# A change to a kernel

A Trainium2 kernel in raw Bass. Each change is traced through the code before it is run; then its result is given, and at the end why.

## The inputs

From the reference program:

~~~python
D_MODEL = 1024
BATCH = 1
SEQ = 512
DEPTH = 1
D_MIX = D_MODEL
SB_HEADS = 8
SB_HEAD_DIM = 64
SB_WIDTH = SB_HEADS * SB_HEAD_DIM
RW_HEADS = 8
RW_HEAD_DIM = 64
RW_WIDTH = RW_HEADS * RW_HEAD_DIM
LORA_W = 64
LORA_A = 64
LORA_G = 128
RW_IN = 3 * RW_WIDTH + LORA_W + LORA_A + LORA_G
SB_IN = 3 * SB_WIDTH
N_IN = SB_IN + RW_IN
Q_BLOCK = 128
N_GROUPS = 4
EXPERTS_PER_GROUP = 8
N_EXPERTS = N_GROUPS * EXPERTS_PER_GROUP
TOP_K_IN_GROUP = 2
D_EXPERT = 256
RMS_EPS = 1e-6
GN_EPS = 64e-5
HEAD_DIM = 64
A_Q_HEADS = 8
A_KV_HEADS = 2
A_WINDOW = 128
B_GROUPS = ((128, 1), (512, 4), (2048, 16))
B_HEADS_PER_GROUP = 8
A_WIDTH = A_Q_HEADS * HEAD_DIM
B_WIDTH = B_HEADS_PER_GROUP * HEAD_DIM
N_BRANCHES = 2
N_BUCKETS = 32
MAX_DISTANCE = 1024
REL_HEADS = A_Q_HEADS + len(B_GROUPS) * B_HEADS_PER_GROUP
IN_WIDTH = sum(PROJ_SIZES)
EPS = 1e-6
NEG_INF = -1e30
_drawn_inputs = setup_inputs
def setup_inputs(seed=0):
    out = dict(first_inputs(seed))
    for name, value in second_inputs(seed + 1).items():
        if name != "x":
            out[name + "_2"] = value
    return out
def setup_inputs(seed=0):
    import zlib
    import numpy as np
    out = dict(_drawn_inputs(seed))
    spreads = {}
    factors = {'sb_out_g': 3.172,
     'rw_w2': 4.104,
     'rw_a0': 3.041,
     'rw_k_k': 3.72,
     'rw_k_a': 4.116,
     'rw_ln_w': 3.579,
     'rw_ln_b': 4.055,
     'router_grp_b': 6.473,
     'router_exp_b': 5.078,
     'final_norm_g': 2.838,
     'norm_gain_2': 8.0,
     'q_norm_a_2': 8.0,
     'k_norm_a_2': 8.0,
     'q_norm_b_2': 8.0,
     'k_norm_b_2': 8.0,
     'sink_a_2': 8.0,
     'b_merge_2': 8.0}
    for name, (base, spread) in spreads.items():
        noise = np.random.default_rng([zlib.crc32(name.encode()), seed]).standard_normal(out[name].shape)
        drawn = base * np.exp(spread * noise) if base else spread * noise
        out[name] = jnp.asarray(drawn.astype(out[name].dtype))
    for name, factor in factors.items():
        out[name] = (out[name] * factor).astype(out[name].dtype)
    return out
~~~

## The kernel

This version passes the check below. Parts that the changes do not touch are left out, as marked.

~~~python
from contextlib import ExitStack
import numpy as np
import concourse.bass as bass
from concourse import mybir
F32 = mybir.dt.float32
F32R = mybir.dt.float32r
I32 = mybir.dt.int32
ALU = mybir.AluOpType
ACT = mybir.ActivationFunctionType
AX_X = mybir.AxisListType.X
P = 128
S = 512
TT = S // P
D = 1024
KC = D // P
NH = 8
HD = 64
HW = NH * HD
# ... lines 19 to 27 left out
CH = 64
NC = S // CH
LEVELS = 6
NG, EPG = 4, 8
NE = NG * EPG
NL = NG + NE
DE = 256
CAP = 64
NB = 6
FRESH = 3
GB, YB = 3, 3
# ... lines 39 to 49 left out
class Scope:
# ... lines 51 to 61 left out
    def sb(self, name, shape, dt=F32):
        return self.stack.enter_context(self.nc.sbuf_tensor(name, shape, dt))
    def sb_right(self, name, shape, dt=F32):
        return self.stack.enter_context(self.nc.sbuf_tensor(name, shape, dt, side="right"))
    def ps(self, name, n=512):
        return self.stack.enter_context(self.nc.psum_tensor(name, [P, n], F32))
    def sem(self, name):
        self.own.append(self.nc.alloc_semaphore(name))
        return self.own[-1]
# ... lines 71 to 112 left out
        self.A, self.const, self.bank = A, const, bank
        self.rows = s.sb("param_rows", [P, P])
        self.loaded, self.padded, self.turned, self.copied, self.made = (
            s.sem(n) for n in ("params_loaded", "param_rows_padded", "params_turned", "params_copied", "constants_made"))
    def load(self, sp, first, last):
        A, rows = self.A, self.rows
# ... lines 119 to 129 left out
        const, ident = self.const, self.const["ident"]
# ... lines 131 to 153 left out
        const, par = self.const, self.const["par"]
# ... lines 155 to 164 left out
        self.src, self.scale, self.gain, self.dst, self.const, self.banks = src, scale, gain, dst, const, banks
# ... lines 166 to 194 left out
def project_first(nc, A, xnT, um, qk, v, const, wts):
# ... lines 196 to 198 left out
    with Scope(nc) as s:
        shifted = s.sb("shifted", [P, 2, S])
# ... lines 201 to 209 left out
        ready = s.sem("u_tile_ready")
# ... lines 211 to 218 left out
        with nc.Block() as block:
# ... lines 220 to 273 left out
            def _(act):
# ... lines 275 to 293 left out
                for j in range(RT):
# ... lines 295 to 299 left out
                    act.activation(shifted[:, j % 2, 1:S], banks[j % NBANK][:, 0:S - 1], ACT.Copy,
                                   scale=par_col(const, mu + j)).then_inc(sh, 1)
                for j in range(2 * FT):
# ... lines 303 to 306 left out
                    act.activation(qk[:, j, :], banks[n % NBANK][:, :], ACT.Copy,
                                   scale=HD ** -0.5 if j < FT else 1.0).then_inc(qk_st, 1)
# ... lines 309 to 354 left out
        both = [s.sb(f"{self.tag}_{n}", [P, 2, KC, self.unit], F32R) for n in ("high", "low")]
# ... lines 356 to 387 left out
def normalize_heads(nc, const, tiles, tag):
    with Scope(nc) as s:
# ... lines 390 to 398 left out
        with nc.Block() as block:
# ... lines 400 to 424 left out
            def _(dve):
                for j in range(n):
                    src, gain, dst = tiles[j]
# ... lines 428 to 430 left out
def stick_breaking(nc, const, qk, v, mixT):
# ... lines 432 to 434 left out
    with Scope(nc) as outer, Scope(nc) as s:
# ... lines 436 to 462 left out
        with nc.Block() as block:
# ... lines 464 to 541 left out
            def _(act):
# ... lines 543 to 552 left out
                def weights(h):
# ... lines 554 to 723 left out
def rwkv_chunks(nc, const, um, R, scratch):
    G = 2 * TT
    vT = um[:, 2 * FT:3 * FT, :]
    with Scope(nc) as s:
# ... lines 728 to 752 left out
        with nc.Block() as block:
            @block.tensor
            def _(pe):
                def scores(f):
# ... lines 757 to 760 left out
                    for r in range(2):
                        if f % 2:
                            pe.wait_ge(sc_st, 4 * (f - 1) + 2 * r + 2)
                        for p in (2 * r, 2 * r + 1):
                            for j, src in enumerate((R["bh"], R["kh"])):
                                for h, hs in halves:
                                    for odd in range(2):
                                        at = (p % 2) * 4 * CH + j * 2 * CH
# ... lines 769 to 829 left out
                def outputs(f):
# ... lines 831 to 833 left out
                    for g in range(G):
                        p, at = g // 2, (g // 2) * 2 * CH
# ... lines 836 to 841 left out
                def states(f):
# ... lines 843 to 846 left out
                    for g in range(G):
                        p, at = g // 2, (g // 2) * 2 * HD
# ... lines 849 to 876 left out
            def _(act):
# ... lines 878 to 889 left out
                def store_corrections(f):
                    bank = l_bank[1] if f % 2 else f_bank
                    for r in range(2):
                        act.wait_ge(gh_ready, 2 * f + r + 1)
                        act.activation(gh[:, f % 2, 4 * r:4 * r + 4, :, :].rearrange("p g k n -> p (g k n)"), bank[r][:, :], ACT.Copy,
                                       scale=-1.0).then_inc(gh_st, 1)
# ... lines 896 to 901 left out
                def store_states(f):
                    for h, hs in halves:
                        act.wait_ge(m_st, 2 * f + h + 1)
                        for p in range(TT):
                            c, at = 2 * p + h, p * 2 * HD + HD
                            ins = act.activation(R["mn"][:, NC * f + c, 1, :], s_bank[h][:, at:at + HD], ACT.Copy,
                                                 scale=R["step"][:, f, c:c + 1] if c < NC - 1 else 1.0)
# ... lines 909 to 980 left out
def rwkv_output(nc, const, R, mixT, next_w):
    with Scope(nc) as s:
# ... lines 983 to 997 left out
        with nc.Block() as block:
# ... lines 999 to 1066 left out
                        dve.tensor_tensor(mixT[:, FT + i, :], y, R["gate"][:, i, :], ALU.mult).then_inc(fin, 1)
            @block.scalar
            def _(act):
                act.preload_act_table_set("natural_log_exp_and_others")
                for i in range(FT):
# ... lines 1072 to 1078 left out
                    act.activation(rs[:, i % 2, :], v_bank[i % 2][:, :], ACT.Ln, scale=1.0 / HD, bias=const["gn_eps"][:, :]).then_inc(lg, 1)
                    act.wait_ge(lg, i + 1)
                    act.activation(rs[:, i % 2, :], rs[:, i % 2, :], ACT.Exp, scale=-0.5).then_inc(rstd, 1)
def out_projection(nc, const, wts, xT, h, tag, out=None, early=None):
    NU = len(wts.cols)
    with Scope(nc) as s:
# ... lines 1085 to 1092 left out
        head = None if early is None else Router(s, *early[0:2], const, h, xT, banks[4:6])
        x_high, x_low, ready, added, stored = (s.sem(f"{tag}_{n}") for n in ("x_high", "x_low", "ready", "added", "stored"))
        wts.used = lambda n: (ready, TT * (n + 1))
        with nc.Block() as block:
            @block.sync
            def _(sp):
# ... lines 1099 to 1104 left out
                if head:
# ... lines 1106 to 1108 left out
                    load_matrix(sp, A, M, "gate", 3, 3)
# ... lines 1110 to 1112 left out
                    sp.wait_ge(ready, TT * (NU - 1))
                    load_matrix(sp, A, M, "gate", 4, 4)
                    load_matrix(sp, A, M, "up", 4, 4)
                    sp.wait_ge(ready, TT * NU)
# ... lines 1117 to 1122 stand in the diff
                        cols = slice(u * UNIT, (u + 1) * UNIT)
                        sp.wait_ge(added, TT * (u + 1))
                        sp.dma_start(out.rearrange("(c p) d -> p c d", p=P)[:, :, cols], h[:, :, cols]).then_inc(stored, 16)
                    sp.wait_ge(stored, 16 * NU)
            @block.tensor
            def _(pe):
                for u in range(NU):
                    wts.wait(pe, u)
                    for k in range(KC):
                        if u == 0:
                            pe.wait_ge(x_low, k + 1)
                        for c in range(TT):
                            n = TT * u + c
                            if k == 0 and n >= nb:
                                pe.wait_ge(added, n - nb + 1)
# ... lines 1138 to 1141 left out
                            if k == KC - 1:
                                m.then_inc(ready, 1)
# ... lines 1144 to 1156 left out
            def _(act):
# ... lines 1158 to 1160 left out
                for k in range(KC):
                    act.activation(x[0][k], xT[:, k, :], ACT.Copy).then_inc(x_high, 1)
# ... lines 1163 to 1192 left out
class Router:
    MADE = 8
    def __init__(self, s, A, M, const, h, room, spare):
        self.A, self.M, self.const, self.h = A, M, const, h
        self.rank_bank, self.total_bank = spare
        self.lists = M["lists"]
        self.rows = room[:, :, :].rearrange("p k t -> p (k t)").rearrange("p (c d) -> p c d", c=TT)
# ... lines 1200 to 1202 left out
        self.lt, self.at = self.hT[0:NL, 0, :], self.hT[:, 1, :].rearrange("p (j n) -> p j n", j=2 * TT)
# ... lines 1204 to 1208 left out
        self.vals = s.sb("place_values", [P, 2, TT, 2])
# ... lines 1210 to 1213 left out
        self.hot = [s.sb(f"expert_hot{i}", [P, TT, EPG]) for i in range(2)]
        self.top = [s.sb(f"expert_top{i}", [P, TT]) for i in range(2)]
        self.full = s.sb("expert_full", [P, 2, TT, NG, EPG])
        self.both = s.sb("expert_both", [P, TT, NE])
# ... lines 1218 to 1220 left out
        self.loaded, self.turned, self.stored, self.scored, self.made = (
            s.sem("router_" + n) for n in ("loaded", "in_turned", "in_stored", "scored", "constants"))
        self.squared, self.rstd, self.lt_st, self.back, self.lg_st, self.scaled = (
# ... lines 1224 to 1226 left out
    def load(self, sp):
        A, loaded = self.A, self.loaded
# ... lines 1229 to 1231 left out
        sp.dma_start(self.b[:, NG:NL], A["router_exp_b"].broadcast_to([P, NE])).then_inc(loaded, 16)
        sp.dma_start(self.M["gain"][:, :], A["norm_ffn_g"].rearrange("l (p k) -> p (l k)", p=P)).then_inc(self.M["gain_in"], 16)
    def constants(self, pool):
        pool.iota(self.desc[:, :], [[-1, EPG]], base=EPG, channel_multiplier=0, allow_small_or_imprecise_dtypes=True).then_inc(self.made, 1)
# ... lines 1236 to 1242 stand in the diff
        u = k * P // UNIT
        if k:
            pe.wait_ge(self.stored, k)
        for c in range(TT):
            pe.wait_ge(added, TT * u + c + 1)
            m = pe.transpose(self.t_bank[:, c * P:(c + 1) * P], self.h[:, c, k * P:(k + 1) * P], self.const["ident"][:, :])
        m.then_inc(self.turned, 1)
    def store(self, act, k):
# ... lines 1251 to 1253 left out
        act.activation(self.hT[:, k % 2, :], self.t_bank[:, :], ACT.Copy, scale=par_col(self.const, PARAM_AT["norm_ffn_g"] + k)).then_inc(self.stored, 1)
# ... lines 1255 to 1259 left out
    def square(self, act, u, added):
        for c in range(TT):
            n = TT * u + c
            act.wait_ge(added, n + 1)
# ... lines 1264 to 1266 left out
    def scale(self, act):
        M = self.M
# ... lines 1269 to 1271 left out
        for c in range(TT):
            act.activation(self.rows[:, c, :], self.h[:, c, :], ACT.Copy, scale=self.rs[:, c:c + 1]).then_inc(self.scaled, 1)
        act.preload_act_table(ACT.Exp)
# ... lines 1275 to 1280 stand in the diff
            sp.dma_start(self.M["xn_dram"][c * P:(c + 1) * P, :], self.rows[:, c, :]).then_inc(self.M["xn_in"], 16)
    def turn_back(self, pe):
        pe.wait_ge(self.lt_st, 1)
        for c in range(TT):
            m = pe.transpose(self.t_bank[:, c * NL:(c + 1) * NL], self.lt[:, c * P:(c + 1) * P], self.const["ident"][0:NL, 0:NL])
        m.then_inc(self.back, 1)
    def rank(self, pe):
        both = self.both[:, :, :].rearrange("p c e -> p (c e)")
# ... lines 1289 to 1296 left out
    def finish(self, dve):
        rs, lg, rstd = self.rs, self.lg, self.rstd
        dve.wait_ge(self.squared, TT * (D // UNIT))
        dve.tensor_reduce(self.ss[:, :], self.part[:, :, :], AX_X, ALU.add).then_inc(rstd, 1)
        dve.wait_ge(rstd, 1)
        dve.tensor_scalar(self.ss[:, :], self.ss[:, :], 1.0 / D, EPS, ALU.mult, ALU.add).then_inc(rstd, 1)
# ... lines 1303 to 1307 left out
        dve.wait_ge(self.back, 1)
        dve.tensor_tensor(lg[:, :, :], self.t_bank[:, 0:TT * NL].rearrange("p (c n) -> p c n", c=TT),
                          rs[:, :].unsqueeze(2).to_broadcast([P, TT, NL]), ALU.mult).then_inc(self.lg_st, 1)
        dve.wait_ge(self.lg_st, 1)
        dve.tensor_tensor(lg[:, :, :], lg[:, :, :], self.b[:, :].unsqueeze(1).to_broadcast([P, TT, NL]), ALU.add).then_inc(self.lg_st, 1)
        dve.wait_ge(self.lg_st, 2)
    def choose(self, dve):
        M, lg, grp, sel, hot, top, full, t32 = self.M, self.lg, self.grp, self.sel, self.hot, self.top, self.full, self.t32
# ... lines 1316 to 1328 left out
        dve.wait_ge(self.made, self.MADE)
# ... lines 1330 to 1335 left out
        first_of_max(sel[:, :, :], top[1][:, :], self.t8[:, :, :], hot[1][:, :, :], EPG)
        for j in range(2):
            step(dve.tensor_tensor(full[:, j, :, :, :], of_group, hot[j][:, :, :].unsqueeze(2).to_broadcast([P, TT, NG, EPG]), ALU.mult))
# ... lines 1339 to 1342 left out
        marks = flat.rearrange("p j c e -> p (j c) e").unsqueeze(2).to_broadcast([P, 2 * TT, 2, NE])
        vals = self.vals[:, :, :, :].rearrange("p j c a -> p (j c) a").unsqueeze(3).to_broadcast([P, 2 * TT, 2, NE])
        step(dve.tensor_tensor(M["marks"][:, :, :, :], marks, vals, ALU.mult))
        dve.wait_ge(self.ranks, 1)
        rank = self.rank_bank[:, 0:TT * NE].rearrange("p (c e) -> p c e", c=TT)
        step(dve.tensor_tensor(t32[:, :, :, :], rank.unsqueeze(1).to_broadcast([P, 2, TT, NE]), flat, ALU.mult))
        step(dve.tensor_reduce(M["places"][:, :, :], t32[:, :, :, :], AX_X, ALU.add))
        self.lists.mark(dve, 0, self.at)
# ... lines 1351 to 1353 left out
        self.lists.store(dve, 0, self.t_bank)
        step(dve.tensor_reduce(self.rf[:, :], self.steps[:, :], AX_X, ALU.add))
        step(dve.tensor_copy(M["rounds"][:, 0:1], self.rf[:, :]))
# ... lines 1357 to 1367 stand in the diff
        dve.tensor_tensor(at, pl.unsqueeze(2).to_broadcast([P, 2 * TT, CAP]),
                          self.M["place_row"][:, :].unsqueeze(1).to_broadcast([P, 2 * TT, CAP]), ALU.is_equal).then_inc(self.marked, 1)
        dve.wait_ge(self.marked, n + 1)
        dve.tensor_scalar(pl, pl, -float(CAP), None, ALU.add).then_inc(self.less, 1)
        dve.wait_ge(self.less, n + 1)
# ... lines 1373 to 1394 stand in the diff
        pool.wait_ge(self.M["xn_in"], 16 * TT)
        pool.wait_ge(self.ready, 1)
        self.gather(pool, 0)
def load_matrix(sp, A, M, name, j, e):
    w = A["exp_w_" + name].rearrange("l e (p k) n -> p (l e) k n", p=P)
    done = M["down_in" if name == "down" else "weights_in"][j]
    sp.dma_start(M[name][j][:, :, :], w[:, bass.ds(e, 1), :, :].rearrange("p a k n -> p (a k) n")).then_inc(done, 16)
# ... lines 1402 to 1408 stand in the diff
        idx, xg, x_in = lists.idx, lists.xg, lists.x_in
        at = s.sb("at_place", [P, 2 * TT, CAP])
        a1 = s.sb("choice_sum", [P, TT])
        gval = s.sb("group_prob", [P, TT])
        xT = [s.sb(f"gathered_t{j}", [P, KC, CAP]) for j in range(2)]
        act_g = [s.sb(f"silu{j}", [P, DE]) for j in range(2)]
        hid_t = [s.sb(f"hidden_t{j}", [P, DE]) for j in range(2)]
        hid = [s.sb(f"hidden{j}", [P, FC, CAP]) for j in range(2)]
        y = [s.sb(f"expert_out{j}", [CAP, D]) for j in range(YB)]
        t_bank = [s.ps(f"gathered_ps{j}") for j in range(2)]
        g_bank = [s.ps(f"hidden_ps{j}") for j in range(2)]
        h_bank = [s.ps(f"hidden_turned_ps{j}") for j in range(2)]
        y_bank = [s.ps(f"expert_ps{j}") for j in range(2)]
        places_free, weighed = s.sem("places_free"), s.sem("choice_weights")
        turned, t_st = s.sem("gathered_turned"), s.sem("gathered_stored")
        gu, silu, mul_r = s.sem("gate_up_ready"), s.sem("silu_ready"), s.sem("hidden_multiplied")
        h_turned, hid_r, y_r = s.sem("hidden_turned"), s.sem("hidden_ready"), s.sem("expert_ready")
        y_lo, y_hi = s.sem("expert_low_stored"), s.sem("expert_high_stored")
        y_out = s.sems("expert_written", YB)
# ... lines 1428 to 1440 stand in the diff
        def rounds(eng):
            return eng.value_load(M["rounds"][0:1, 0:1], min_val=1, max_val=S // CAP)
        with nc.Block() as block:
            @block.sync
            def _(sp):
                last = rounds(sp)
                with sp.Fori(0, last) as rnd:
                    for e in range(NE - NB + 1):
                        if e < NE - NB:
                            sp.wait_ge(gu, rnd * NE + e + 1)
                            load_matrix(sp, A, M, "gate", e % NB, e + NB)
# ... lines 1452 to 1456 left out
                    sp.sem_inc(seen_sp)
                    with sp.If(rnd + 1 < last):
                        for j in range(NB):
                            load_expert(sp, A, M, j, j)
                sp.dma_start(M["second_w"], second_columns(A)[0][:, :, second_columns(A)[1][0]:second_columns(A)[1][0] + UNIT]).then_inc(const["second_w_in"], 16)
# ... lines 1462 to 1474 stand in the diff
                    for i in range(1, NE + LAG):
                        if i < NE:
                            if i >= GB:
                                pool.wait_ge(turned, rnd * NE + i - GB + 1)
                                pool.sem_inc(seen)
                            lists.gather(pool, i)
                        e = i - LAG
                        if e >= 0:
# ... lines 1483 to 1489 stand in the diff
                    pool.wait_ge(lists.ready, rnd + 2)
                    pool.sem_inc(seen)
                    lists.gather(pool, 0)
                pool.wait_ge(x_in[0], last * (16 * len(range(0, NE, GB))) + 16)
            @block.tensor
            def _(pe):
                def turn_tokens(rnd, e):
                    pe.wait_ge(x_in[e % GB], uses(rnd, e, GB) * 16 + 16)
                    pe.sem_inc(seen_pe)
                    cols = xg[e % GB][:, :].rearrange("c (p k) -> c k p", k=KC)
                    for k in range(KC):
                        x = pe.transpose(t_bank[e % 2][:, k * CAP:(k + 1) * CAP], cols[:, k, :], const["ident"][0:CAP, 0:CAP])
                    x.then_inc(turned, 1)
                def gate_and_up(rnd, e):
                    pe.wait_ge(w_in[e % NB], uses(rnd, e, NB) * 32 + 32)
                    pe.wait_ge(t_st, rnd * NE + e + 1)
                    for k in range(KC):
                        for a, w in enumerate((wg[e % NB], wu[e % NB])):
                            x = pe.matmul(g_bank[e % 2][a * CAP:(a + 1) * CAP, 0:DE], xT[e % 2][:, k, :], w[:, k, :],
                                          start=(k == 0), stop=(k == KC - 1))
                    x.then_inc(gu, 1)
                def turn_hidden(rnd, e):
                    pe.wait_ge(mul_r, rnd * NE + e + 1)
                    pe.sem_inc(seen_pe)
                    cols = hid_t[e % 2][:, :].rearrange("c (p f) -> c f p", f=FC)
                    for f in range(FC):
                        x = pe.transpose(h_bank[e % 2][:, f * CAP:(f + 1) * CAP], cols[CAP:P, f, :], const["ident"][CAP:P, CAP:P])
                    x.then_inc(h_turned, 1)
                def down(rnd, e):
                    pe.wait_ge(hid_r, rnd * NE + e + 1)
                    pe.wait_ge(d_in[e % NB], uses(rnd, e, NB) * 16 + 16)
                    pe.wait_ge(y_lo, rnd * NE + e + 1)
                    pe.wait_ge(y_hi, rnd * NE + e + 1)
                    for f in range(FC):
                        for half in range(2):
# ... lines 1525 to 1530 stand in the diff
                        if e + 1 < NE:
                            turn_tokens(rnd, e + 1)
                        gate_and_up(rnd, e)
                        if e:
# ... lines 1535 to 1541 stand in the diff
                act.sem_inc(y_hi)
                act.preload_act_table(ACT.Silu)
                def store_high(rnd, e):
# ... lines 1545 to 1553 stand in the diff
                        if e:
                            store_high(rnd, e - 1)
# ... lines 1556 to 1562 stand in the diff
                def square_gained(c):
                    act.wait_ge(gained, c + 1)
                    if c:
                        act.wait_ge(gsquared, c)
# ... lines 1567 to 1577 left out
            def _(dve):
                dve.sem_inc(y_lo)
                dve.sem_inc(y_lo)
                def store_low(rnd, e):
# ... lines 1582 to 1588 stand in the diff
                                      M["gain"][:, :].unsqueeze(2).to_broadcast([P, KC, CAP]), ALU.mult).then_inc(t_st, 1)
                def choice_weights():
                    dve.wait_ge(M["exps"], 2)
                    p2, w = M["second_exp"][:, :], M["weights"]
                    dve.tensor_reduce(gval[:, :], M["group_exp"][:, :, :], AX_X, ALU.add).then_inc(weighed, 1)
                    dve.tensor_scalar(a1[:, :], p2, 1.0, None, ALU.add).then_inc(weighed, 1)
                    dve.wait_ge(weighed, 2)
                    dve.reciprocal(gval[:, :], gval[:, :]).then_inc(weighed, 1)
                    dve.reciprocal(a1[:, :], a1[:, :]).then_inc(weighed, 1)
                    dve.wait_ge(weighed, 4)
                    dve.tensor_tensor(w[:, 0, :], gval[:, :], a1[:, :], ALU.mult).then_inc(weighed, 1)
# ... lines 1600 to 1606 stand in the diff
                    for e in range(NE):
                        if e + 1 < NE:
                            store_tokens(rnd, e + 1)
                        dve.wait_ge(silu, rnd * NE + e + 1)
                        dve.tensor_tensor(hid_t[e % 2][CAP:P, :], g_bank[e % 2][CAP:P, 0:DE],
                                          act_g[e % 2][CAP:P, :], ALU.mult).then_inc(mul_r, 1)
                        if e:
                            store_low(rnd, e - 1)
                        dve.wait_ge(h_turned, rnd * NE + e + 1)
# ... lines 1616 to 1636 stand in the diff
                dve.wait_ge(fin, 1)
                dve.reciprocal(inv[:, :], ss[0][:, :]).then_inc(fin, 1)
                dve.wait_ge(gsquared, TT)
                dve.wait_ge(fin, 2)
                dve.tensor_tensor(ss[1][:, :], ss[1][:, :], inv[:, :], ALU.mult).then_inc(fin, 1)
                dve.wait_ge(fin, 3)
                dve.tensor_scalar(ss[1][:, :], ss[1][:, :], 1.0 / D, EPS, ALU.mult, ALU.add).then_inc(fin, 1)
# ... lines 1644 to 1649 left out
BUCKETS = 32
SKEW = 16
COL = {"qa": 0, "ka": 512, "va": 640, "qb": 768, "kb": 2304, "vb": 3840, "ga": 5376, "gb": 5888, "mg": 6400}
class BiasRows:
    def __init__(self, s, A, const, room, bank):
        self.A, self.const, self.bank = A, const, bank
        self.hot = room[0:BUCKETS, 0:2 * 512].rearrange("p (a x) -> p a x", a=2)
        self.rel = room[0:BUCKETS, 2 * 512:2 * 512 + 4 * NH]
        self.tab = room[0:2 * NH, 3 * 512:5 * 512].rearrange("p (a x) -> p a x", a=2)
        self.loaded, self.ready, self.added, self.stored, self.gains = (
            s.sem("bias_" + n) for n in ("loaded", "ready", "added", "stored", "head_gains"))
    def load(self, sp):
        A, loaded = self.A, self.loaded
        sp.dma_start(self.hot, A["const_bucket_hot"][0:2].rearrange("g b x -> b g x")).then_inc(loaded, 16)
# ... lines 1664 to 1666 left out
    def pick(self, pe):
        pe.wait_ge(self.loaded, 64)
        for a in range(2):
            pe.matmul(self.bank[a][0:2 * NH, :], self.rel[:, 2 * a * NH:2 * (a + 1) * NH], self.hot[:, a, :],
                      start=True, stop=True).then_inc(self.ready, 1)
# ... lines 1672 to 1700 left out
def project_second(nc, A, const, hT, T, wts):
# ... lines 1702 to 1727 left out
    with Scope(nc) as s:
        sq, rs = (T["scratch"][:, i * 2 * S:(i + 1) * 2 * S].rearrange("p (b t) -> p b t", b=2) for i in range(2))
        sq_part = [s.sb(f"qk_sq_{n}", [P, b, S], F32R) for n, b in (("high", 2), ("low", 1))]
        bank = [s.ps(f"proj_ps{i}") for i in range(NBANK)]
# ... lines 1732 to 1735 left out
        ready = s.sem("projected")
# ... lines 1737 to 1739 left out
        squared, summed, logged, rstd, gained, qk_st = (s.sem("head_norm_" + n) for n in ("squared", "summed", "logged", "rstd", "gained", "stored"))
        with nc.Block() as block:
            @block.sync
            def _(sp):
                rows = T["v_dram"].rearrange("(c p) w -> p c w", p=P)
# ... lines 1745 to 1853 left out
            def _(dve):
# ... lines 1855 to 1862 left out
                for m, (u, *_) in enumerate(jobs):
# ... lines 1864 to 1868 left out
                    u, kind, x, dst, gain, perm = jobs[n]
# ... lines 1870 to 1875 left out
                    if kind == "ka":
                        for head in range(2):
                            at = slice(head * HD, (head + 1) * HD)
# ... lines 1879 to 1885 left out
def windowed_attention(nc, const, T, next_w):
    HU = 4
# ... lines 1888 to 1890 left out
    with Scope(nc) as s:
# ... lines 1892 to 1925 left out
        def part(g, i, q, h, what):
            if g == 0:
                return (nm, dn)[what][:, 2 * i + q, h:h + 1]
            dst, at = (T["y0"], T["y12"])[g - 1], HW + what * NH + HU * q + h
            return dst[:, i, at:at + 1]
        with nc.Block() as block:
# ... lines 1932 to 1945 left out
            def _(dve):
# ... lines 1947 to 1950 left out
                def bias(u, h):
# ... lines 1952 to 1963 left out
                    elif g == 1:
                        at = lo - (i * P - CH)
                        tile = T["band1"][:, head, at:at + w]
                    else:
                        at = lo - (i - 1) * P
# ... lines 1969 to 2008 left out
            def _(pe):
                def scores(n):
# ... lines 2011 to 2013 left out
                    rows = slice(i * P, (i + 1) * P)
# ... lines 2015 to 2018 left out
                    for k in range(2 if g == 2 else 1):
                        for odd in range(2):
                            at = slice(odd * HD, (odd + 1) * HD)
# ... lines 2022 to 2089 left out
class GroupMerge:
# ... lines 2091 to 2100 left out
    def exps(self, act):
# ... lines 2102 to 2104 left out
    def weigh(self, dve):
        n = [0]
        def step(ins):
            n[0] += 1
            ins.then_inc(self.st, 1)
            dve.wait_ge(self.st, n[0])
        m, e, d, y = self.m, self.e, self.d, self.y
        nm = [x[:, :, HW:HW + NH] for x in y]
        den = [x[:, :, HW + NH:HW + 2 * NH] for x in y]
        dve.wait_ge(self.loaded, 16)
        step(dve.tensor_tensor(m[:, :, :], nm[0], nm[1], ALU.min))
        step(dve.tensor_copy(d[0][:, :, :], den[0]))
        for j in range(2):
            step(dve.tensor_tensor(e[j][:, :, :], m[:, :, :], nm[j], ALU.subtract))
        for j in range(2):
            dve.wait_ge(self.exped, j + 1)
            step(dve.tensor_tensor(d[j][:, :, :], e[j][:, :, :], den[j], ALU.mult))
        step(dve.tensor_tensor(d[0][:, :, :], d[0][:, :, :], d[1][:, :, :], ALU.add))
        step(dve.reciprocal(d[0][:, :, :], d[0][:, :, :]))
        for j in range(2):
            step(dve.tensor_tensor(e[j][:, :, :], e[j][:, :, :], d[0][:, :, :], ALU.mult))
        for c in range(TT):
            for j in range(2):
                o = y[j][:, c, 0:HW].rearrange("p (h d) -> p h d", h=NH)
                step(dve.tensor_tensor(o, o, e[j][:, c, :].unsqueeze(2).to_broadcast([P, NH, HD]), ALU.mult))
            step(dve.tensor_tensor(y[0][:, c, 0:HW], y[0][:, c, 0:HW], y[1][:, c, 0:HW], ALU.add))
        assert n[0] == self.STEPS
# ... lines 2132 to 2139 left out
def gate_and_merge(nc, A, const, hT, T, merged, wts, next_w):
# ... lines 2141 to 2144 left out
    with Scope(nc) as s:
# ... lines 2146 to 2155 left out
        bank = [s.ps(f"gate_ps{i}") for i in range(NBANK)]
# ... lines 2157 to 2160 left out
        turned, t_st, ready, sig_r, gated, part = (
# ... lines 2162 to 2286 left out
def second_block(nc, A, const, out, keys):
    with Scope(nc) as b2:
# ... lines 2289 to 2291 left out
        T = {"ya": y_ab[:, 0:TT * HW].rearrange("p (c w) -> p c w", c=TT),
             "scratch": y_ab, "qk_a": None,
             "y0": y_ab[:, TT * HW:].rearrange("p (c w) -> p c w", c=TT),
             "part_dram": nc.dram_tensor("class_part_dram", (S, HW + 2 * NH), F32, kind="Internal").ap(),
             "v_dram": nc.dram_tensor("class_v_dram", (S, 2 * HW), F32, kind="Internal").ap(),
# ... lines 2297 to 2324 left out
def program(nc, A, out):
    Scope.ended = []
    with Scope(nc) as g:
        const = {"h": g.sb("h", [P, TT, D]), "ident": g.sb("ident", [P, P]), "par": g.sb("params", [P, N_PARAMS]),
                 "heads": g.sb("heads", [P, P]), "heads_exact": g.sb("heads_exact", [P, P], F32R),
                 "head_gains": g.sb("head_gains", [P, 4]), "sink": g.sb("sink", [P, NH]),
                 "bias_dram": nc.dram_tensor("bias_rows_dram", (4, NH, SKEW, 512), F32, kind="Internal").ap(),
# ... lines 2332 to 2339 left out
                      "ones": once.sb("ones", [P, P])})
        M = {"gate": [], "up": [], "down": [], "places": once.sb("places", [P, 2, TT]), "marks": once.sb("place_marks", [P, 2 * TT, 2, NE]),
             "place_row": once.sb("place_row", [P, CAP]), "gain": once.sb("ffn_gain", [P, KC]),
# ... lines 2343 to 2350 stand in the diff
        with Scope(nc) as moe:
            M["weights_in"] = moe.sems("gate_and_up_loaded", NB)
            M["down_in"] = moe.sems("down_loaded", NB)
            def place_experts(n):
                for j in range(len(M["gate"]), n):
                    M["gate"].append(moe.sb_right(f"w_gate{j}", [P, KC, DE]))
                    M["up"].append(moe.sb_right(f"w_up{j}", [P, KC, DE]))
                    M["down"].append(moe.sb_right(f"w_down{j}", [P, FC, D]))
            def place_shared():
                M["gate"].append(part[0].rearrange("p (k n) -> p k n", k=KC))
                M["up"].append(part[1].rearrange("p (k n) -> p k n", k=KC))
                M["down"].append(part[2].rearrange("p (f d) -> p f d", f=FC))
            with Scope(nc) as b1:
# ... lines 2364 to 2368 left out
                with Scope(nc) as mid:
# ... lines 2370 to 2381 left out
                    wts = SplitWeights(b1, "w_out", A["w_out"].rearrange("l (k p) n -> p (l k) n", p=P), list(range(0, D, UNIT)), UNIT, raw=raw)
                    with Scope(nc) as rw:
                        R = {"gate": part[2].rearrange("p (f t) -> p f t", f=FT), "bonus": rw.sb("bonus", [P, FT, S]),
# ... lines 2385 to 2396 left out
                with Scope(nc) as before:
                    parts = [[before.sb_right(f"w_out_{n}{i}", [P, KC, UNIT], F32R) for n in ("high", "low")]
                             + [before.sb_right(f"wo_x_high{i}", [P, KC // 2, S], F32R)] for i in range(2)]
                place_experts(NB)
                M["lists"] = Lists(moe, M)
# ... lines 2402 to 2408 stand in the diff
    def bucket(rel):
        half, exact = BUCKETS // 2, BUCKETS // 4
        n = np.abs(rel)
# ... lines 2412 to 2418 left out
    hot = np.stack([(bucket(r)[None, :] == np.arange(BUCKETS)[:, None]) for r in rels]).astype(np.float32)
    ok = [np.abs(band) <= 128, np.abs(band) <= 64, np.abs(apart) <= 64, apart % 4 == 0]
    window = np.stack([np.broadcast_to(np.where(o, 0.0, NEG), (NH, 512)) for o in ok]).astype(np.float32)
    return {"const_bucket_hot": np.ascontiguousarray(hot), "const_window": np.ascontiguousarray(window)}
# ... lines 2423 to 2426 left out
    arrays, A = {}, {}
# ... lines 2428 to 2430 left out
        A[name] = nc.dram_tensor(name + "_dram", a.shape, mybir.dt.from_np(a.dtype), kind="ExternalInput").ap()
# ... lines 2432 to 2435 left out
~~~

## The check

Each version is built for the chip and then run in the instruction-level simulator with its race detector on. The run must end, and the outputs must be finite and agree with the reference within bounds. A version can fail by a data race, a semaphore race, a deadlock, NaN or inf, wrong values, a read of memory that it has not written, or a refusal by the build. The simulator fills memory that was never written with NaN and refuses most reads of bytes that still belong to an earlier tile.

## Change 1, to the kernel above

~~~diff
--- before.py
+++ after.py
@@ -1117,6 +1117,7 @@
                     load_matrix(sp, A, M, "down", 4, 4)
                     head.store_rows(sp)
                     load_expert(sp, A, M, 5, 5)
+                    head.store_sums(sp)
                     sp.wait_ge(M["xn_in"], 16 * TT)
                 if out is not None:
                     for u in range(NU):
@@ -1236,7 +1237,7 @@
         pool.iota(self.steps[:, :], [[CAP, S // CAP]], base=0, channel_multiplier=0, allow_small_or_imprecise_dtypes=True).then_inc(self.made, 1)
         for j in range(2):
             pool.iota(self.vals[:, j, :, 0], [[P, TT]], base=-S, channel_multiplier=1, allow_small_or_imprecise_dtypes=True).then_inc(self.made, 1)
-            pool.iota(self.vals[:, j, :, 1], [[2 * P, TT]], base=j - 2 * S, channel_multiplier=2, allow_small_or_imprecise_dtypes=True).then_inc(self.made, 1)
+            pool.memset(self.vals[:, j, :, 1], 1.0).then_inc(self.made, 1)
         pool.iota(self.M["place_row"][:, :], [[1, CAP]], base=0, channel_multiplier=0, allow_small_or_imprecise_dtypes=True).then_inc(self.made, 1)
         pool.memset(self.M["rounds"][:, :], 0).then_inc(self.made, 1)
     def turn(self, pe, k, added):
@@ -1275,6 +1276,8 @@
         act.wait_ge(self.less, 2)
         act.activation(M["group_exp"][:, :, :], self.t4[:, :, :], ACT.Exp).then_inc(M["exps"], 1)
         act.activation(M["second_exp"][:, :], M["second_exp"][:, :], ACT.Exp).then_inc(M["exps"], 1)
+    def store_sums(self, sp):
+        sp.dma_start(self.M["sums_dram"].rearrange("(c p) d -> p c d", p=P), self.h[:, :, :]).then_inc(self.M["sums_in"], 16)
     def store_rows(self, sp):
         for c in range(TT):
             sp.wait_ge(self.scaled, c + 1)
@@ -1357,11 +1360,13 @@
 class Lists:
     def __init__(self, s, M):
         self.M = M
-        self.idx = s.sb_right("list_places", [CAP, NE, 2], I32)
-        self.offs, self.placed = s.sb_right("place_offsets", [CAP, 2, NE]), s.sb_right("placed", [CAP, 2, NE])
+        self.idx = s.sb_right("list_places", [CAP, NE], I32)
+        self.offs, self.placed = s.sb_right("place_offsets", [CAP, NE]), s.sb_right("placed", [CAP, NE])
+        self.weights = s.sb_right("list_weights", [P, NE])
         self.xg = [s.sb_right(f"gathered{j}", [CAP, D]) for j in range(GB)]
         self.marked, self.less, self.listed, self.shifted, self.ready = (
             s.sem("places_" + n) for n in ("marked", "less", "listed", "shifted", "stored"))
+        self.weighed, self.weights_in, self.back = s.sem("list_weights_ready"), s.sem("list_weights_stored"), s.sem("places_put_back")
         self.zeroed, self.offs_made, self.x_in = s.sem("gathered_zeroed"), s.sem("offsets_made"), s.sems("tokens_gathered", GB)
     def mark(self, dve, n, at):
         pl = self.M["places"][:, :, :].rearrange("p j c -> p (j c)")
@@ -1373,22 +1378,35 @@
     def product(self, pe, n, at, bank):
         pe.wait_ge(self.marked, n + 1)
         for jc in range(2 * TT):
-            x = pe.matmul(bank[0:CAP, 0:2 * NE], at[:, jc, :], self.M["marks"][:, jc, :, :].rearrange("p a e -> p (a e)"),
-                          start=(jc == 0), stop=(jc == 2 * TT - 1))
+            x = pe.matmul(bank[0:CAP, 0:NE], at[:, jc, :], self.M["marks"][:, jc, 0, :], start=(jc == 0), stop=(jc == 2 * TT - 1))
         x.then_inc(self.listed, 1)
+    def weigh(self, pe, n, at, bank):
+        pe.wait_ge(self.marked, n + 1)
+        for a in range(2):
+            for jc in range(2 * TT):
+                x = pe.matmul(bank[a * CAP:(a + 1) * CAP, NE:2 * NE], at[:, jc, :], self.M["marks"][:, jc, 1, :],
+                              start=(jc == 0), stop=(jc == 2 * TT - 1))
+        x.then_inc(self.weighed, 1)
+    def mark_first(self, dve, at):
+        pl = self.M["places"][:, :, :].rearrange("p j c -> p (j c)")
+        dve.tensor_scalar(pl, pl, float(CAP), None, ALU.add).then_inc(self.back, 1)
+        dve.wait_ge(self.back, 1)
+        self.mark(dve, 1, at)
     def store(self, dve, n, bank):
         dve.wait_ge(self.listed, n + 1)
         dve.wait_ge(self.offs_made, 1)
-        dve.tensor_tensor(self.placed[:, :, :], bank[0:CAP, 0:2 * NE].rearrange("p (a e) -> p a e", a=2), self.offs[:, :, :],
-                          ALU.add).then_inc(self.shifted, 1)
+        dve.tensor_tensor(self.placed[:, :], bank[0:CAP, 0:NE], self.offs[:, :], ALU.add).then_inc(self.shifted, 1)
         dve.wait_ge(self.shifted, n + 1)
-        dve.tensor_copy(self.idx[:, :, :].rearrange("p e a -> p a e"), self.placed[:, :, :]).then_inc(self.ready, 1)
+        dve.tensor_copy(self.idx[:, :], self.placed[:, :]).then_inc(self.ready, 1)
+    def store_weights(self, dve, n, bank):
+        dve.wait_ge(self.weighed, n + 1)
+        dve.tensor_copy(self.weights[:, :], bank[:, NE:2 * NE]).then_inc(self.weights_in, 1)
     def gather(self, pool, e):
         pool.indirect_dma_start(out=self.xg[e % GB][:, :], out_offset=None, in_=self.M["xn_dram"],
-                                in_offset=bass.IndirectOffsetOnAxis(ap=self.idx[:, e, 0:1], axis=0),
+                                in_offset=bass.IndirectOffsetOnAxis(ap=self.idx[:, e:e + 1], axis=0),
                                 bounds_check=S - 1, oob_is_err=False).then_inc(self.x_in[e % GB], 16)
     def first_gather(self, pool):
-        pool.iota(self.offs[:, :, :], [[S, 2], [0, NE]], base=S, channel_multiplier=0, allow_small_or_imprecise_dtypes=True).then_inc(self.offs_made, 1)
+        pool.iota(self.offs[:, :], [[0, NE]], base=S, channel_multiplier=0, allow_small_or_imprecise_dtypes=True).then_inc(self.offs_made, 1)
         for j in range(GB):
             pool.memset(self.xg[j][:, :], 0.0).then_inc(self.zeroed, 1)
         pool.wait_ge(self.zeroed, GB)
@@ -1402,7 +1420,7 @@
 def load_expert(sp, A, M, j, e):
     for name in ("gate", "up", "down"):
         load_matrix(sp, A, M, name, j, e)
-def experts(nc, A, const, h, xn_dram, y_dram, M):
+def experts(nc, A, const, h, M):
     with Scope(nc) as s:
         wg, wu, wd, w_in, d_in = M["gate"], M["up"], M["down"], M["weights_in"], M["down_in"]
         lists = M["lists"]
@@ -1428,13 +1446,12 @@
         seen, seen_sp, seen_pe = s.sem("waits_seen"), s.sem("slots_seen"), s.sem("gathers_seen")
         gain_in = s.sem("final_gain_loaded")
         fin_g = M["up"][5][:, :, :].rearrange("p k n -> p (k n)")[:, 0:D]
-        rows = y_dram[0:2 * S, :].rearrange("(c p k) d -> p c k d", p=P, k=2)
-        yg = [M["gate"][j][:, :, :].rearrange("p k n -> p (k n)").rearrange("p (a d) -> p a d", a=2) for j in (4, 5, 0, 2)]
+        rows = M["sums_dram"].rearrange("(c p) d -> p c d", p=P)
         sq = [M["up"][j][:, :, :].rearrange("p k n -> p (k n)")[:, 0:D] for j in (4, 0)]
         ss = [s.sb(f"fin_ss{i}", [P, TT]) for i in range(2)]
         inv = s.sb("fin_inverse", [P, TT])
         got = s.sems("rows_back", TT)
-        added, gained = s.sem("rows_added"), s.sem("fin_gained")
+        gained, marked = s.sem("fin_gained"), s.sem("choices_weighed")
         squared, gsquared, fin, root = s.sem("fin_squares"), s.sem("fin_gained_squares"), s.sem("fin_step"), s.sem("fin_root")
         def uses(rnd, e, n):
             return rnd * len(range(e % n, NE, n)) + e // n
@@ -1462,13 +1479,14 @@
                 sp.dma_start(fin_g, A["final_norm_g"].rearrange("(a d) -> a d", a=1).broadcast_to([P, D])).then_inc(gain_in, 16)
                 sp.wait_ge(places_free, last + 1)
                 for c in range(TT):
-                    sp.dma_start(yg[c], rows[:, c, :, :]).then_inc(got[c], 16)
+                    sp.dma_start(h[:, c, :], rows[:, c, :]).then_inc(got[c], 16)
             @block.gpsimd
             def _(pool):
-                def write_rows(places, e):
-                    return pool.indirect_dma_start(out=y_dram, out_offset=bass.IndirectOffsetOnAxis(ap=places, axis=0),
-                                                   in_=y[e % YB][:, :], in_offset=None, bounds_check=2 * S - 1,
-                                                   oob_is_err=False).then_inc(y_out[e % YB], 16)
+                def add_rows(e):
+                    return pool.indirect_dma_start(out=M["sums_dram"], out_offset=bass.IndirectOffsetOnAxis(ap=idx[:, e:e + 1], axis=0),
+                                                   in_=y[e % YB][:, :], in_offset=None, bounds_check=S - 1, oob_is_err=False,
+                                                   compute_op=ALU.add).then_inc(y_out[e % YB], 16)
+                pool.wait_ge(M["sums_in"], 16)
                 pool.sem_inc(places_free)
                 last = rounds(pool)
                 with pool.Fori(0, last) as rnd:
@@ -1483,7 +1501,10 @@
                             pool.wait_ge(y_lo, rnd * NE + e + 3)
                             pool.wait_ge(y_hi, rnd * NE + e + 3)
                             pool.sem_inc(seen)
-                            write_rows(idx[:, e, 1:2], e)
+                            if e:
+                                pool.wait_ge(y_out[(e - 1) % YB], uses(rnd, e - 1, YB) * 16 + 16)
+                                pool.sem_inc(seen)
+                            add_rows(e)
                     for j in range(YB):
                         pool.wait_ge(y_out[j], (rnd + 1) * (16 * len(range(j, NE, YB))))
                     pool.sem_inc(places_free)
@@ -1525,6 +1546,8 @@
                             x = pe.matmul(y_bank[e % 2][half * CAP:(half + 1) * CAP, :], hid[e % 2][:, f, :],
                                           wd[e % NB][:, f, half * 512:(half + 1) * 512], start=(f == 0), stop=(f == FC - 1))
                     x.then_inc(y_r, 1)
+                pe.wait_ge(marked, 1)
+                lists.weigh(pe, 1, at[:, :, :], h_bank[0])
                 with pe.Fori(0, rounds(pe)) as rnd:
                     turn_tokens(rnd, 0)
                     for e in range(NE):
@@ -1535,7 +1558,8 @@
                             down(rnd, e - 1)
                         turn_hidden(rnd, e)
                     down(rnd, NE - 1)
-                    lists.product(pe, rnd + 1, at[:, :, :], h_bank[0])
+                    lists.weigh(pe, rnd + 2, at[:, :, :], h_bank[0])
+                    lists.product(pe, rnd + 2, at[:, :, :], h_bank[0])
             @block.scalar
             def _(act):
                 act.sem_inc(y_hi)
@@ -1545,9 +1569,11 @@
                     act.wait_ge(y_r, rnd * NE + e + 1)
                     if e >= YB:
                         act.wait_ge(y_out[e % YB], uses(rnd, e, YB) * 16)
-                    act.activation(y[e % YB][:, 512:D], y_bank[e % 2][CAP:P, :], ACT.Copy).then_inc(y_hi, 1)
+                    act.activation(y[e % YB][:, 512:D], y_bank[e % 2][CAP:P, :], ACT.Copy,
+                                   scale=lists.weights[CAP:P, e:e + 1]).then_inc(y_hi, 1)
                 with act.Fori(0, rounds(act)) as rnd:
                     act.wait_ge(places_free, rnd + 1)
+                    act.wait_ge(lists.weights_in, rnd + 1)
                     for e in range(NE):
                         act.wait_ge(gu, rnd * NE + e + 1)
                         act.activation(act_g[e % 2][CAP:P, :], g_bank[e % 2][0:CAP, 0:DE], ACT.Silu).then_inc(silu, 1)
@@ -1556,7 +1582,7 @@
                     store_high(rnd, NE - 1)
                 act.preload_act_table(ACT.Sqrt)
                 def square(c):
-                    act.wait_ge(added, 2 * c + 2)
+                    act.wait_ge(got[c], 16)
                     if c:
                         act.wait_ge(squared, c)
                     act.activation(sq[0], h[:, c, :], ACT.Square, accum_out=ss[0][:, c:c + 1]).then_inc(squared, 1)
@@ -1582,7 +1608,7 @@
                     dve.wait_ge(y_r, rnd * NE + e + 1)
                     if e >= YB:
                         dve.wait_ge(y_out[e % YB], uses(rnd, e, YB) * 16)
-                    dve.tensor_copy(y[e % YB][:, 0:512], y_bank[e % 2][0:CAP, :]).then_inc(y_lo, 1)
+                    dve.tensor_scalar(y[e % YB][:, 0:512], y_bank[e % 2][0:CAP, :], lists.weights[0:CAP, e:e + 1], None, ALU.mult).then_inc(y_lo, 1)
                 def store_tokens(rnd, e):
                     dve.wait_ge(turned, rnd * NE + e + 1)
                     dve.tensor_tensor(xT[e % 2][:, :, :], t_bank[e % 2][:, :].rearrange("p (k c) -> p k c", k=KC),
@@ -1600,7 +1626,13 @@
                     dve.wait_ge(weighed, 5)
                     dve.tensor_tensor(w[:, 1, :], w[:, 0, :], p2, ALU.mult).then_inc(weighed, 1)
                     dve.wait_ge(weighed, 6)
+                    hot = M["marks"][:, :, 1, :]
+                    dve.tensor_tensor(hot, hot, w[:, :, :].rearrange("p j c -> p (j c)").unsqueeze(2).to_broadcast([P, 2 * TT, NE]),
+                                      ALU.mult).then_inc(marked, 1)
                 choice_weights()
+                lists.mark_first(dve, at[:, :, :])
+                lists.store_weights(dve, 0, h_bank[0])
+                dve.wait_ge(lists.weights_in, 1)
                 dve.wait_ge(M["gain_in"], 16)
                 with dve.Fori(0, rounds(dve)) as rnd:
                     store_tokens(rnd, 0)
@@ -1616,21 +1648,15 @@
                         dve.tensor_copy(hid[e % 2][:, :, :].rearrange("p f c -> p (f c)"), h_bank[e % 2][:, 0:FC * CAP]).then_inc(hid_r, 1)
                     store_low(rnd, NE - 1)
                     dve.wait_ge(places_free, rnd + 2)
-                    lists.mark(dve, rnd + 1, at[:, :, :])
+                    lists.mark(dve, rnd + 2, at[:, :, :])
                     lists.store(dve, rnd + 1, h_bank[0])
+                    lists.store_weights(dve, rnd + 1, h_bank[0])
                 dve.wait_ge(gain_in, 16)
                 def gain(c):
                     dve.wait_ge(squared, c + 1)
                     dve.tensor_tensor(h[:, c, :], h[:, c, :], fin_g, ALU.mult).then_inc(gained, 1)
-                for c in range(TT):
-                    dve.wait_ge(got[c], 16)
-                    for j in range(2):
-                        if j:
-                            dve.wait_ge(added, 2 * c + 1)
-                        dve.scalar_tensor_tensor(out=h[:, c, :], in0=yg[c][:, j, :], scalar=M["weights"][:, j, c:c + 1], in1=h[:, c, :],
-                                                 op0=ALU.mult, op1=ALU.add).then_inc(added, 1)
-                    if c:
-                        gain(c - 1)
+                for c in range(1, TT):
+                    gain(c - 1)
                 dve.wait_ge(squared, TT)
                 dve.tensor_scalar(ss[0][:, :], ss[0][:, :], 1.0 / D, EPS, ALU.mult, ALU.add).then_inc(fin, 1)
                 gain(TT - 1)
@@ -2343,8 +2369,8 @@
              "group_exp": once.sb("group_exp", [P, TT, NG]), "second_exp": once.sb("second_exp", [P, TT]),
              "weights": once.sb("route_weights", [P, 2, TT]), "rounds": once.sb("rounds", [P, 1], I32),
              "xn_dram": nc.dram_tensor("ffn_in_dram", (S, D), F32, kind="Internal").ap(),
-             "xn_in": g.sem("ffn_in_stored"), "gain_in": g.sem("ffn_gain_loaded"), "exps": g.sem("route_exps")}
-        y_dram = nc.dram_tensor("expert_rows_dram", (2 * S, D), F32, kind="Internal").ap()
+             "sums_dram": nc.dram_tensor("token_sums_dram", (S, D), F32, kind="Internal").ap(),
+             "sums_in": g.sem("token_sums_stored"), "xn_in": g.sem("ffn_in_stored"), "gain_in": g.sem("ffn_gain_loaded"), "exps": g.sem("route_exps")}
         keys = g.sb_right("slot_scratch_and_keys", [P, 3 * KC * DE])
         part = [keys[:, i * KC * DE:(i + 1) * KC * DE] for i in range(3)]
         M["second_w"] = part[0].rearrange("p (k n) -> p k n", k=KC)
@@ -2402,7 +2428,7 @@
                 split = ([[parts[i][a][:, :, :] for i in range(2)] for a in range(2)],
                          [[parts[k // 4][2][:, k % 4, :] for k in range(KC)], [x_low[:, k, :] for k in range(KC)]])
                 out_projection(nc, const, wts, mixT, const["h"], "wo", early=(A, M, split))
-            experts(nc, A, const, const["h"], M["xn_dram"], y_dram, M)
+            experts(nc, A, const, const["h"], M)
         once.stack.close()
         second_block(nc, A, const, out, keys)
 def shape_constants():
~~~

### Trace

1. The hunks in order.
   - `out_projection` SP: `head.store_sums(sp)` added after `load_expert(sp, A, M, 5, 5)`.
   - `constants`: the second plane of `vals` becomes `memset` 1.0.
   - `Router.store_sums`: DMA of `h` into `sums_dram`, semaphore `sums_in`.
   - `Lists`: `idx`, `offs`, `placed` lose a factor 2. New are `weights` [P, NE], semaphores `weighed`, `weights_in`, `back`, and the functions `weigh`, `mark_first`, `store_weights`. `product` uses columns 0:NE.
   - `experts`: `yg` and `added` go, `marked` comes, and `rows` is over `sums_dram`.
   - SP reloads `h` from DRAM. Pool scatter-adds, one DMA at a time.
   - PE gets one `weigh` before the loop and one per round. ACT and DVE scale `y` by list weights. The final DVE sum loop shrinks to `gain`.
   - `program`: `y_dram` goes, `sums_dram` and `sums_in` come.

2. `store_sums`: is `h` complete when SP reads it? `store_rows` has waited `scaled` up to 4. ACT's scaling uses `rs`, which DVE makes after `squared >= TT * (D // UNIT)`, and ACT's `square` waits `added` n+1 for every tile. So every residual add is done. The DMA may outlive the block, but `h` and `sums_in` both belong to scope `g`. The next write of `h` is SP's reload, behind `places_free >= last + 1`. Pool increments that only after `pool.wait_ge(M["sums_in"], 16)`. Ordered.

3. Constants: each j gives one iota and one memset with one increment each, as before, so `MADE = 8` still fits. `vals[..., 0]` is token − 512 and `offs` is 512. A filled slot gives its token number. An empty slot gives 512, above `bounds_check=S - 1`, and is skipped by both gather and add.

4. `Lists` counts. Router: `mark` 0 gives `marked`=1, `less`=1; `product` 0 gives `listed`=1; `store` 0 gives `shifted`=1, `ready`=1. In experts `mark_first` adds 64 to `pl`, waits `back >= 1`, then `mark` 1 gives `marked`=2 and `less`=2, leaving `pl` at original − 64. The weights list therefore uses the original places, matching round 0's idx.
   - Round 0 end: DVE `mark` n=2 makes `marked` 3. PE `weigh` n=2 and `product` n=2 wait for 3. `product` makes `listed` 2, and `store` n=1 waits for 2. `shifted` becomes 2 and the wait is 2. `ready` becomes 2 and Pool waits `rnd + 2` = 2.
   - `weighed`: 1 from the first `weigh`, waited by `store_weights` 0. It is 2 after round 0, waited by `store_weights` 1.
   - Round 3: `marked` wait 6, after increments 1+1+4 = 6. `listed` wait 5, after 1+4. All agree.

5. Which values does `weigh` multiply? `marks[:, jc, 1, :]` holds the one-hot times 1.0. DVE multiplies by `w` flattened as (j c), the same order as `marks` and `pl`. PE waits the local `marked >= 1` for this product, then `lists.marked >= 2` for `at`. Router's product reads only plane 0. In round 0 the next write of `at` comes after DVE waited `weighed` 1; in later rounds `listed` covers it. No overlap.

6. PSUM. `weigh` writes `h_bank[0]` partitions 0–63, then 64–127, columns 32:64. Does a `start` there or in `product` destroy the earlier result? The Trainium skill's PSUM page says that first_mm clears bits of bank × quadrants and leaves data. The `weigh` groups are finished before `product` starts on columns 0:32, and matmuls complete in program order. Both regions read by DVE are fully written: `bank[:, NE:2 * NE]` covers all 128 partitions.

7. Does PE reuse `h_bank[0]` while DVE still reads it? In round 0, `dve.wait_ge(lists.weights_in, 1)` precedes every `mul_r`, which `turn_hidden` waits for. In round 1 DVE has no direct wait after `store_weights` 1. However, ACT waits `weights_in >= 2` before its silu, DVE waits `silu >= 33`, then produces `mul_r` 33, which PE waits for. The chain closes both the bank reuse and DVE's own read of `weights` in `store_low`. At round end `mark` is awaited before `weigh`; DVE's copies out of the banks precede `mark`.

8. `lists.weights` overwritten while ACT still scales expert 31? DVE first waits `places_free >= rnd + 2`. Pool raises it after all `y_out`, and the last add waited `y_hi >= rnd*32 + 34`. Closed.

9. Operands. ACT input is `y_bank[CAP:P]` and scale `weights[CAP:P, e:e+1]`, both starting at partition 64, fp32. DVE input and scalar start at partition 0, with only one PSUM input. Pool's new memset and DMAs touch no PSUM. The accumulate is issued from GpSimd, which the Trainium skill's DMA page requires.

10. Accumulate hazards. The DMA page warns that duplicate indices in one DMA lose additions, and that overlapping accumulates lose updates. A token chooses two different experts, so each list has distinct tokens; the repeated 512 is out of bounds. Across DMAs: e=1 waits `y_out[0] >= 16`; e=3 waits `y_out[2] >= 16`; e=4 waits `y_out[0]` at uses(0,3)=1, so 32; e=31 waits `y_out[0]` (30%3=0) at 10*16+16=176. For rnd=1, e=1: uses = 11, wait 192; round 0 gave 11*16=176, plus the new one is 192. e=0 in a later round follows the all-`y_out` wait. The very first add follows `sums_in`. Serial throughout.

11. Could that serial wait cycle? Pool waits for a DMA already issued, which needs no engine. Gathers for i are issued before the add for i−LAG. ACT and DVE wait only for old `y_out` values. PE's early `weigh` waits for DVE, which needs `exps` from the router only; DVE then waits PE. No cycle.

12. Tail. SP waits `places_free >= last + 1`, after every add landed, then reloads `h[:, c, :]` from the same (c p) layout as stored. ACT `square(c)` waits `got[c] >= 16` directly. Its scratch `up[4]` is free because that SP wait follows all expert work. DVE lost its `got` wait, but `gain(c)` waits `squared >= c + 1`, which implies `got[c]`. `gain(0..2)` run in the loop and `gain(3)` after, so `gained` still reaches 4. Lines 1567 to 1577, which call the squares, are left out.

13. Values. The result is h plus Σ weight × expert row, as before, with scaling moved ahead of the sum. Empty slots get weight 0 and finite zeroed or older rows. `xg` is memset, so no NaN enters.

14. Space. The three shrunken tiles save 384 bytes per partition and `list_weights` takes 128, so right-side use falls. The semaphore count rises by four net; the total cannot be formed from the printed lines.

15. Weighing: no fault was met. The riskiest new access is the read-modify-write into `sums_dram`, closed by `pool.wait_ge(y_out[(e - 1) % YB], uses(rnd, e - 1, YB) * 16 + 16)`. Next is the `h_bank[0]` reuse, closed by `pe.wait_ge(mul_r, rnd * NE + e + 1)`. The forecast is that the version passes, with a small residue for the left-out lines and builder treatment of the accumulating indirect DMA.

Verdict before the run: it passes the check (chance of passing: 84 in 100).

### Result

The version passed the check. It also gave the right result on a Trainium2 chip.

## Why change 1 passed

A near version failed with a data race:

~~~text
PsumBankConflict: PSUM bank conflict (core 0): DVE READ(hidden_turned_ps0) and the earlier PE WRITE(hidden_turned_ps0) both use PSUM bank 4, partitions 0-31, and nothing orders them: the earlier instruction is PE instruction #4189 and engine DVE is only synchronized with PE instructions through #4181.
Prior Instruction I-7862 :  PE Matmult out=[dt.float32@hidden_turned_ps0_set+32:[[512, 64], [1, 32]]] in=[dt.float32@place_marks_set+480:[[512, 128], [1, 32]], dt.float32@at_place_set+448:[[512, 128], [1, 64]]] start_tensor_calc=False stop_tensor_calc=True tile_size=(128, 64) tile_position=(0, 0) 
[cut]
~~~

From that version to this one:

~~~diff
--- before.py
+++ after.py
@@ -1559,6 +1559,6 @@
                         turn_hidden(rnd, e)
                     down(rnd, NE - 1)
+                    lists.weigh(pe, rnd + 2, at[:, :, :], h_bank[0])
                     lists.product(pe, rnd + 2, at[:, :, :], h_bank[0])
-                    lists.weigh(pe, rnd + 2, at[:, :, :], h_bank[0])
             @block.scalar
             def _(act):
~~~

The easiest place to break is PSUM bank `h_bank[0]` at the end of a round. PE runs two jobs there: `lists.weigh` writes columns 32:64 on partitions 0–127, and `lists.product` writes columns 0:32 on partitions 0–63. DVE's `lists.store` reads columns 0:32 with `dve.wait_ge(self.listed, n + 1)` as its only wait on PE, and `listed` is raised by product's last matmul.

This version issues `weigh` first. Matmuls complete in program order (Trainium skill, TensorE page), so `listed` also covers every `weigh` matmul, and no PE write remains in the bank while DVE reads. `store_weights` comes after that.

The near version put `product` first. Its `listed` let DVE read while `weigh` still wrote. The message shows this: DVE is synchronized "only" through #4181, likely product's last matmul, and the write is #4189 at `hidden_turned_ps0` +32 with stop set and `place_marks_set` as input. That fits the eighth `weigh` matmul for `a = 0`. The columns are disjoint, yet the conflict is by bank and partitions 0-31. The PSUM page gives the same rule: bank × quadrant, not address.

The `weigh` before the loop is safe too: DVE's next step is `store_weights`, which waits `weighed`.

The trace in hindsight. The forecast was right. Step 6 comes nearest to deciding it: "The `weigh` groups are finished before `product` starts" and matmuls complete in order. It uses this only for the accumulation bits, though. Neither step 6 nor step 7 sets DVE's `store` read, released by `listed`, against a `weigh` still writing the same bank, which is the risk the near version shows. Step 15 ranks other accesses as riskiest. Recounted: `marked` 6 and `listed` 5 in round 3, `y_out` 176 and 192, 384 bytes saved, a net four semaphores added (five new, `added` gone). Step 12 leans on left-out lines for the squares. The pass settles step 15's doubt over the accumulating indirect DMA, and the chip run supports it separately.

To carry over. When a second group of matmuls is added to a PSUM bank that another engine reads after a semaphore, check that what the reader has waited for covers the last matmul issued into that bank's quadrants before the read, even where the columns are disjoint.
